# A change to a kernel

A Trainium2 kernel in raw Bass. Each change is traced through the code before it is run; then its result is given, and at the end why.

## The inputs

From the reference program:

~~~python
D_MODEL = 2048
BATCH = 1
SEQ = 256
DEPTH = 1
N_META = 16
D_ATTN = D_MODEL // 2
N_HEADS_SB = 16
HEAD_DIM_SB = D_ATTN // N_HEADS_SB
D_POOL = D_MODEL // 4
POOL_WINDOWS = (2, 4, 8, 16)
N_POOL_GROUPS = len(POOL_WINDOWS)
POOL_GROUP_DIM = D_POOL // N_POOL_GROUPS
D_CONV = D_MODEL // 4
CONV_WIDTH = 31
D_MIX = D_ATTN + D_POOL + D_CONV
D_IN_PROJ = 3 * D_ATTN + D_POOL + 2 * D_CONV
D_FF = ((8 * D_MODEL + 3 * 256 - 1) // (3 * 256)) * 256
BLOCK_Q = 128
EPS = 1e-6
kernel_name = "hybrid_stickbreak_pool_conformer_trunk"
_drawn_inputs = setup_inputs
def setup_inputs(seed: int = 0) -> dict:
    key = jax.random.key(seed)
    ks = jax.random.split(key, 20)
    f32 = jnp.float32
    def nrm(k, shape, scale):
        return jax.random.normal(k, shape, f32) * scale
    def gain(k, shape):
        return 1.0 + 0.05 * jax.random.normal(k, shape, f32)
    return {
        "x": nrm(ks[0], (BATCH, SEQ, D_MODEL), 1.0),
        "meta_tokens": nrm(ks[1], (N_META, D_MODEL), 1.0),
        "pre_mix_g": gain(ks[2], (DEPTH, D_MODEL)),
        "w_in": nrm(ks[3], (DEPTH, D_MODEL, D_IN_PROJ), D_MODEL ** -0.5),
        "w_pool": nrm(ks[4], (DEPTH, N_POOL_GROUPS, POOL_GROUP_DIM, POOL_GROUP_DIM), POOL_GROUP_DIM ** -0.5),
        "pool_scale": gain(ks[5], (DEPTH, D_POOL)),
        "w_dw": nrm(ks[6], (DEPTH, CONV_WIDTH, D_CONV), CONV_WIDTH ** -0.5),
        "b_dw": nrm(ks[7], (DEPTH, D_CONV), 0.02),
        "conv_ln_g": gain(ks[8], (DEPTH, D_CONV)),
        "conv_ln_b": nrm(ks[9], (DEPTH, D_CONV), 0.02),
        "w_pw": nrm(ks[10], (DEPTH, D_CONV, D_CONV), D_CONV ** -0.5),
        "mix_out_g": gain(ks[11], (DEPTH, D_MIX)),
        "w_out": nrm(ks[12], (DEPTH, D_MIX, D_MODEL), D_MIX ** -0.5),
        "post_mix_g": gain(ks[13], (DEPTH, D_MODEL)),
        "pre_ffn_g": gain(ks[14], (DEPTH, D_MODEL)),
        "w_gate": nrm(ks[15], (DEPTH, D_MODEL, D_FF), D_MODEL ** -0.5),
        "w_up": nrm(ks[16], (DEPTH, D_MODEL, D_FF), D_MODEL ** -0.5),
        "w_down": nrm(ks[17], (DEPTH, D_FF, D_MODEL), D_FF ** -0.5),
        "post_ffn_g": gain(ks[18], (DEPTH, D_MODEL)),
    }
def setup_inputs(seed=0):
    import zlib
    import numpy as np
    out = dict(_drawn_inputs(seed))
    spreads = {}
    factors = {'pool_scale': 2.684, 'b_dw': 3.513, 'conv_ln_b': 7.02}
    for name, (base, spread) in spreads.items():
        noise = np.random.default_rng([zlib.crc32(name.encode()), seed]).standard_normal(out[name].shape)
        drawn = base * np.exp(spread * noise) if base else spread * noise
        out[name] = __import__('jax').numpy.asarray(drawn.astype(out[name].dtype))
    for name, factor in factors.items():
        out[name] = (out[name] * factor).astype(out[name].dtype)
    return out
~~~

## The kernel

This version passes the check below. Parts that the changes do not touch are left out, as marked.

~~~python
from contextlib import ExitStack
import concourse.bass as bass
from concourse import mybir
F32 = mybir.dt.float32
F32R = mybir.dt.float32r
ALU = mybir.AluOpType
ACT = mybir.ActivationFunctionType
AX = mybir.AxisListType
P = 128
EPS = 1e-6
NEG = -1e30
WSLOTS = 4
CK = 4
# ... lines 14 to 20 stand in the diff
    META = meta.shape[0]
    TOK = META + SEQ
    NQ = SEQ // P
    KT = D // P
    TAPS, DC = w_dw.shape[1], w_dw.shape[2]
# ... lines 26 to 28 left out
    DH = 64
    FF = w_gate.shape[2]
    FT = FF // P
    CT = DC // P
    PT = DP // P
    KPAD = 3 * P
    GROUPS = DA // BLK
    HPG = BLK // DH
    assert NQ == 2 and P < TOK - P and TOK <= KPAD and PG == P
    Q_CONV = 0
    Q_POOL = Q_CONV + 4 * CK
    Q_ATT = Q_POOL + 2 * CK
    PER_G = 3 * CK
    Q_OUT = Q_ATT + GROUPS * PER_G
# ... lines 43 to 63 left out
    POOL_AT = Q_POOL + 2 * CK + LAG + 1
    TAP_ORDER = [(w, t) for pair in range(CT // 2) for w in range(TAPS) for t in (2 * pair, 2 * pair + 1)]
    TAPS_AT, n_taps = {}, 0
    for q in range(TAP_FROM, SC + PER_G + 4):
        many = 0 if q in (POOL_AT, POOL_AT + 1, pair_at(2) + SUMS + NEAR - 1) else 1 if q - NEAR in PAIR_AT else 2 if q + 1 - SUMS - NEAR in PAIR_AT else 4
        TAPS_AT[q] = range(n_taps, min(n_taps + many, len(TAP_ORDER)))
        n_taps = TAPS_AT[q].stop
# ... lines 71 to 76 stand in the diff
    PE_SSP = Q_POOL + 16
    PE_LNM = Q_TAPS + TAPS - 1
    PE_LNV = PE_LNM + 4
    PE_PW = PE_LNV + 9
    PE_SSC = PE_PW + 6
    PE_SSA = Q_OUT + 13
    X_AGAIN = Q_OUT + 14
    OUT_K = KT // 2
    SIDE_G = DN_OUT = D // DCOLS
    OUT_G = 2 * DN_OUT
    OC = OUT_K // 2
    KT0 = {True: DA // P, False: 0}
    pool_bank = [0, 5]
# ... lines 90 to 95 left out
    NG = NFG + DW
# ... lines 97 to 101 left out
    BEGIN = [Q_FFN + KT * g for g in range(NFG)] + [Q_DOWN + FT * n for n in range(DW)]
# ... lines 103 to 125 left out
    with ExitStack() as ctx:
        top = [(nc.sbuf_base + 63) // 64 * 64]
        def place(nbytes):
            at = top[0]
            top[0] += nbytes
            return at
        def sb_at(name, shape, dt, at):
            return nc.alloc_sbuf_tensor_at(name, shape, dt, offset=at)
# ... lines 134 to 155 left out
        xs = sb_at("xs", [P, NQ, D], F32, a_xt)
# ... lines 157 to 161 left out
        assert 32 * P * len(SEVEN_F) + 8 * DCOLS <= 4 * KT * SEQ and 24 * P * (len(SEVEN_U) - IN_U) <= 4 * KT * SEQ
        side = sb_at("side", [P, KT * SEQ], F32, a_y)
        a_c = place(4 * 1152)
        cst = sb_at("cst", [P, 1152], F32, a_c)
        cst_r = sb_at("cst_r", [P, 1152], F32R, a_c)
        a_ff = place(4 * FT * 2 * SEQ)
        ffn = sb_at("ffn", [P, FT, 2, SEQ], F32R, a_ff)
# ... lines 169 to 174 stand in the diff
            for d in dims:
                n *= d
            ap = tensor[:, at:at + n]
# ... lines 178 to 182 left out
        ident, c = carve(cst, 0, P)
        ones, c = carve(cst, c, P)
        NV = 3 * KT + PT + 3 * CT
        NB = NV - KT
        vec, c = carve(cst, c, NV)
        dw, c = carve(cst, c, TAPS * CT)
        eps, c = carve(cst, c, 1)
        ss0, c = carve(cst, c, 3)
        ssx, c = carve(cst, c, NQ, 2)
        ident_r, _ = carve(cst_r, c, P)
        blk, c = carve(cst, c, P)
        r0, c = carve(cst, c, 3)
# ... lines 195 to 204 left out
        V_PRE, V_MIX, V_FFN = 0, KT, 2 * KT
        V_PS, V_BDW = 3 * KT, 3 * KT + PT
        V_LNG, V_LNB = V_BDW + CT, V_BDW + 2 * CT
# ... lines 208 to 214 stand in the diff
        assert c <= KT * SEQ
        GP = TAPS - 1
        SM = TOK - META + (TOK - P) + (TOK - 2 * P)
        S0, S1, S2 = 0, TOK - META, TOK - META + TOK - P
        glu, c = carve(arena, 0, CT, GP + TOK)
        xsm = arena[:, c:c + D // MSEG]
# ... lines 221 to 228 left out
        qb, kb, vb, vT = [None] * 2, [None] * 2, [None] * 2, [None] * 2
# ... lines 230 to 232 left out
        a_s, e = carve(arena, e, 2, TOK)
        sg, e = carve(arena, e, 2, TOK)
        assert e - c <= 2 * SEQ + 4 * KPAD + 3 * BLK
        qb[0], c = carve(arena, c, 2, SEQ)
        kb[0], c = carve(arena, c, 2, KPAD)
        vb[0], c = carve(arena, c, 2, KPAD)
        vT[0], c = carve(arena, c, 3, BLK)
        over = c
        qb[1], c = carve(arena, c, 2, SEQ)
        kb[1], c = carve(arena, c, 2, KPAD)
        vb[1], c = carve(arena, c, 2, KPAD)
# ... lines 244 to 252 left out
        xr, e = carve(arena, over, 3, D)
        assert e <= c
        pu, e = carve(arena, over, PT, TOK)
# ... lines 256 to 259 left out
        yg, e = carve(arena, over, NQ, D)
        assert e <= AR
        xrow, e = carve(arena, 0, NQ, D)
        ps = ctx.enter_context(nc.psum_tensor("ps", [P, 8, 512], F32))
        def sem(name):
            return ctx.enter_context(nc.semaphore(name))
# ... lines 266 to 285 stand in the diff
        lnm_made, ln_cent, ln_sq, lnv_made, ln_r, ln_y, ln_act, pw_made, oc_done, ssc_made, rc_done, cn_done, \
            conv_hi, conv_lo = (sem(n) for n in ("lnm_made", "ln_cent", "ln_sq", "lnv_made", "ln_r", "ln_y", "ln_act",
                                                 "pw_made", "oc_done", "ssc_made", "rc_done", "cn_done",
                                                 "conv_hi", "conv_lo"))
        v_kept, q_kept, k_kept, vt_made, vt_kept = (
            sem("v_kept"), sem("q_kept"), sem("k_kept"), sem("vt_made"), sem("vt_kept"))
        z_made, zm_done, log_step, sp_done, sum_made, lw_done, wt_done, o_made, o_sq, o_hi, o_acc, o_lo = (
            sem(n) for n in ("z_made", "zm_done", "log_step", "sp_done", "sum_made", "lw_done", "wt_done", "o_made",
                             "o_sq", "o_hi", "o_acc", "o_lo"))
        ssa_made, ra_done, part_kept, out_half, y_done, y_sq, yg_done, ssr_done, r1_done = (
            sem(n) for n in ("ssa_made", "ra_done", "part_kept", "out_half", "y_done", "y_sq", "yg_done", "ssr_done",
# ... lines 297 to 328 left out
            if kt < CK:
                return ps[:, 4 + 2 * m + kt // 2, kt % 2 * P:(kt % 2 + 1) * P]
            return ps[:, 4 + kt % CK, m * P:(m + 1) * P]
# ... lines 332 to 340 stand in the diff
                    if not isinstance(q, int):
                        sp_eng.sem_inc(slot_free, 1)
                sp_eng.dma_start(raw[:, slot, :].rearrange("p (k n) -> p k n", k=kts),
                                 src[:, kt:kt + kts, bass.ds(n0, cols)]).then_inc(raw_landed[slot], 16)
            for i in range(2):
                for b, col in enumerate((C_A, C_GATE)):
# ... lines 347 to 352 stand in the diff
            with sp_eng.Fori(0, GROUPS) as g:
                for b, col in enumerate((2 * DA, 0, DA)):
                    for s in range(CK):
                        load(win_v, s * CK, col + g * BLK, g * PER_G + (Q_ATT + b * CK + s), s)
            for g in range(OUT_G):
                for s in range(OC):
                    q = Q_OUT + g * OC + s
# ... lines 360 to 380 left out
            for m in range(NQ):
                for cols in OUT_PIECES[m]:
                    n += 1
                    sp_eng.wait_ge(res_done, n)
                    sp_eng.dma_start(out_v[:, m, cols], acc_of(m, cols)).then_inc(stored, 16)
            sp_eng.wait_ge(stored, 16 * n)
        @block.gpsimd
        def _(pool):
            pool.memset(ident, 0.0).then_inc(const_step, 1)
            pool.memset(ones, 1.0).then_inc(const_step, 1)
            pool.memset(eps, EPS).then_inc(const_step, 1)
            pool.memset(negtri, -1.0).then_inc(const_step, 1)
            pool.memset(negones, -1.0).then_inc(const_step, 1)
# ... lines 394 to 399 stand in the diff
                               channel_multiplier=1).then_inc(blk_step, 1)
# ... lines 401 to 408 stand in the diff
                pool.affine_select(mask[:, at:at + n], mask[:, at:at + n], [[1, n]], ALU.is_gt, NEG, base=base,
                                   channel_multiplier=-1).then_inc(const_ready, 1)
            at = 0
            for v in (mix_out_g, pre_ffn_g, pool_scale, b_dw, conv_ln_g, conv_ln_b):
                n = v.shape[1] // P
# ... lines 414 to 428 stand in the diff
            pool.wait_ge(const_ready, 2)
            pool.tensor_copy(negtri_r, negtri).then_inc(signs_rounded, 1)
            pool.tensor_copy(negones_r, negones).then_inc(signs_rounded, 1)
            pool.wait_ge(glu_done, 2)
            pool.memset(kb[0][:, :, TOK:KPAD], 0.0).then_inc(pads0, 1)
            pool.memset(vb[0][:, :, TOK:KPAD], 0.0).then_inc(pads0, 1)
            pool.wait_ge(pm_done, NPG + 1)
            pool.tensor_tensor(sq4[:, 0:2, :], sq4[:, 0:2, :], sq4[:, 2:4, :], ALU.add).then_inc(tiles_added, 1)
            pool.wait_ge(tiles_added, 1)
            pool.tensor_tensor(sq4[:, 0, :], sq4[:, 0, :], sq4[:, 1, :], ALU.add).then_inc(tiles_added, 1)
            pool.wait_ge(pn_done, PT)
            pool.memset(kb[1][:, :, TOK:KPAD], 0.0).then_inc(pads_ready, 1)
# ... lines 441 to 454 left out
        def hi_view(ap):
            return ap.bitcast(F32)
        def x_turned(kt, lo=0, hi=SEQ):
            at = kt // XBANKS % 2 * SEQ
            return ps[:, 2 + kt % XBANKS, at + lo:at + hi]
        @block.scalar
        def _(act):
            def split_hi(q, slot, turn):
                act.wait_ge(raw_landed[slot], landed(q))
                if not isinstance(q, int) or q >= WSLOTS:
                    act.wait_ge(chunks_used, q - WSLOTS + 1)
                act.activation(w_hi[:, slot, :], raw[:, slot, :], ACT.Copy).then_inc(hi_done, 1)
            def split(q):
                split_hi(q, q % WSLOTS, q // WSLOTS)
            step = [0]
            def inv_rms(dst, src, n, done):
                act.activation(dst, src, ACT.Ln, bias=eps[0:dst.shape[0]], scale=1.0 / n).then_inc(log_step, 1)
                step[0] += 1
                act.wait_ge(log_step, step[0])
                act.activation(dst, dst, ACT.Exp, scale=-0.5).then_inc(done, 1)
# ... lines 475 to 516 stand in the diff
                    act.wait_ge(sp_done, pr)
                act.activation(lg, zm, ACT.Abs).then_inc(log_step, 1)
                step[0] += 1
                act.wait_ge(log_step, step[0])
                act.activation(lg, lg, ACT.Exp, scale=-1.0).then_inc(log_step, 1)
# ... lines 522 to 534 left out
            def y_squares(n, m):
# ... lines 536 to 538 left out
                act.activation(h2rows[:, NQ - 1, D - DCOLS:D], ysb[:, m, n * DCOLS:(n + 1) * DCOLS], ACT.Square,
                               accum_out=ssy[:, m, n:n + 1]).then_inc(y_sq, 1)
            for q in range(WSLOTS, Q_FFN):
                split(q)
# ... lines 543 to 545 left out
                if q == X_AGAIN:
                    act.wait_ge(o_lo, PAIRS)
# ... lines 548 to 590 stand in the diff
                    if g >= 2:
                        act.wait_ge(o_made, HPG // 2 * (g - 1))
                    for m in range(2):
                        act.copy(vT[g % 2][:, :, m * P:(m + 1) * P],
                                 ps[:, 5 + m, 0:KPAD].rearrange("p (k d) -> p k d", k=3)).then_inc(vt_kept, 1)
                if q - VALUES - LAG in PAIR_AT:
                    head_pair_out(PAIR_AT[q - VALUES - LAG])
                if q - NEAR in PAIR_AT:
                    soft(PAIR_AT[q - NEAR])
                if q == PE_MIX + LAG:
                    act.wait_ge(mix_made, 1)
                    for g in range(NPG):
                        act.activation(mf[:, g, :], ps[:, 5 + g // 2, (g % 2) * SEQ:(g % 2 + 1) * SEQ], ACT.Copy,
                                       scale=vec[:, V_PS + g:V_PS + g + 1]).then_inc(pm_done, 1)
# ... lines 605 to 765 left out
            for k, (m, j) in enumerate(QUARTERS):
# ... lines 767 to 771 left out
                if j == 1:
                    act.wait_ge(sst_done, m + 1)
                    inv_rms(rd[:, m:m + 1], sst[:, m:m + 1], D, rd_done)
        @block.vector
        def _(dve):
            def split_lo(q, slot):
                dve.wait_ge(hi_done, q + 1)
                dve.tensor_tensor(w_lo[:, slot, :], raw[:, slot, :], hi_view(w_hi[:, slot, :]),
# ... lines 780 to 814 stand in the diff
                dve.tensor_tensor(zm, ps[:, 5:7, 0:SM], mask2, ALU.add).then_inc(zm_done, 1)
            def softplus(pr):
                dve.wait_ge(lg_done, pr + 1)
                dve.scalar_tensor_tensor(sp, zm, 0.0, lg, ALU.max, ALU.add).then_inc(sp_done, 1)
            def softplus_split(pr):
# ... lines 820 to 822 left out
                dve.tensor_tensor(sp_lo, sp, hi_view(sp_hi), ALU.subtract).then_inc(sp_lo_done, 1)
# ... lines 824 to 848 left out
            def gained(n, m):
                cols = slice(n * DCOLS, (n + 1) * DCOLS)
# ... lines 851 to 855 left out
            def rows(m, n):
                cols = slice(n * DCOLS, (n + 1) * DCOLS)
# ... lines 858 to 861 left out
            def first_input_lo(m, *kts):
                for kt in kts:
                    dve.wait_ge(h2_hi, CK * m + kt // 2 * 2 + 2)
                    cols = slice(m * P, (m + 1) * P)
                    dve.scalar_tensor_tensor(uf[:, kt, 1, cols], turned_at(kt, m), vec[:, V_FFN + kt:V_FFN + kt + 1],
                                             hi_view(uf[:, kt, 0, cols]), ALU.mult, ALU.subtract).then_inc(h2_lo, 1)
            def input_lo(*kts):
                for kt in kts:
                    dve.wait_ge(h2_hi, CK + kt + 1)
                    dve.scalar_tensor_tensor(uf[:, kt, 1, :], ps[:, 4 + kt % CK, 0:SEQ],
                                             vec[:, V_FFN + kt:V_FFN + kt + 1], hi_view(uf[:, kt, 0, :]),
                                             ALU.mult, ALU.subtract).then_inc(h2_lo, 1)
            for q in range(WSLOTS, Q_FFN):
# ... lines 875 to 889 stand in the diff
                        dve.wait_ge(vec_done, 2)
                        dve.wait_ge(pads_ready, 1)
                        dve.wait_ge(glu_done, 1)
                    if n == 2 * TAPS:
                        dve.wait_ge(glu_done, 2)
                    src = glu[:, t, META + w:META + w + SEQ]
                    tap = dw[:, w * CT + t:w * CT + t + 1]
                    if w == 0:
                        dve.tensor_scalar(cy[:, t, :], src, tap, vec[:, V_BDW + t:V_BDW + t + 1],
                                          ALU.mult, ALU.add).then_inc(tap_done, 1)
# ... lines 900 to 906 left out
                if q == POOL_AT:
                    dve.wait_ge(pu_kept, 2)
                    src = pu
                    for n in range(NPG):
                        d = 1 << n
                        lo = 2 * d - 1
                        dst = (pw0, pw1)[n % 2]
# ... lines 914 to 1174 left out
        def _(pe):
            def products(q, slot, kts, rhs, outs, first, last, one_bank):
                pe.wait_ge(lo_done, q + 1)
                for k, kt in enumerate(kts):
                    x_hi, x_lo = rhs(kt)
                    for m in range(2):
# ... lines 1181 to 1185 left out
                        mm = pe.matmul(outs[m], w_lo[:, slot, at], x_hi, start=False,
                                       stop=last and k == len(kts) - 1, skip_group_check=True)
                mm.then_inc(chunks_used, 1)
            def pairs(q, slot, kts, fresh, bank, first, last):
                pe.wait_ge(lo_done, q + 1)
                for k, kt in enumerate(kts):
                    if fresh:
                        pe.wait_ge(h2_lo, kt + 1)
                    for m in range(2):
# ... lines 1195 to 1197 left out
                        mm = pe.matmul(ps[:, bank + m, 0:SEQ], w_lo[:, slot, at], u[:, kt, 0, 0:SEQ], start=False,
# ... lines 1199 to 1208 left out
            def column_sums(dst, srcs, made):
                for n, s in enumerate(srcs):
                    mm = pe.matmul(dst, ones, s, start=n == 0, stop=n == len(srcs) - 1)
                mm.then_inc(made, 1)
            def keep_warm(n):
                for _ in range(n):
# ... lines 1215 to 1262 stand in the diff
                    pe.wait_ge(vec_landed, 16 * 7)
# ... lines 1264 to 1274 stand in the diff
                        at = slice(k * BLK + m * P, k * BLK + (m + 1) * P)
                        pe.matmul(outs[m], w_hi[:, q, at], x_hi, start=kt == 0, stop=False, skip_group_check=True)
                        pe.matmul(outs[m], w_hi[:, q, at], x_lo, start=False, stop=False, skip_group_check=True)
                        mm = pe.matmul(outs[m], w_lo[:, q, at], x_hi, start=False, stop=kt == KT - 1,
# ... lines 1279 to 1286 stand in the diff
                    pe.wait_ge(u_lo, (s + 1) * CK)
                    products(q0 + s, s, range(s * CK, (s + 1) * CK), lambda kt: normed(kt, lo), outs,
                             s == 0, s == CK - 1, one_bank)
            for i in range(2):
                if i:
                    pe.wait_ge(a_kept, i)
                    proj(i * 2 * CK + Q_CONV, wide(0))
# ... lines 1294 to 1300 stand in the diff
            proj(Q_POOL + CK, wide(pool_bank[1]))
            tiles_of = ((S0, META), (S1, P), (S2, 2 * P))
            def scores(pr):
                g, t = 2 * pr // HPG, 2 * pr % HPG // 2
                pe.wait_ge(k_kept, g + 1)
                pe.wait_ge(q_kept, g + 1)
# ... lines 1307 to 1311 left out
                for k, (at, t0) in enumerate(tiles_of):
                    for e in range(2):
                        half = slice(e * DH, e * DH + DH)
                        mm = pe.matmul(ps[:, 5 + e, at:at + TOK - t0], kb[g % 2][half, t, k * P:(k + 1) * P],
                                       qb[g % 2][half, t, t0 - META:SEQ], start=k == 0, stop=k == 2,
                                       skip_group_check=True)
# ... lines 1318 to 1349 left out
            def side_work(q):
# ... lines 1351 to 1387 left out
                if q in (PE_PW, PE_PW + 1):
# ... lines 1389 to 1391 left out
                    for m in range(2):
                        d0 = (2 * b + m) * P
                        for t in range(CT):
                            mm = pe.matmul(ps[:, b, m * SEQ:(m + 1) * SEQ], wpw[:, t, d0:d0 + P], mf[:, t, :],
                                           start=t == 0, stop=t == CT - 1)
                    mm.then_inc(pw_made, 1)
                if q == PE_SSC:
                    pe.wait_ge(tiles_added, 8)
                    pe.wait_ge(v_kept, GROUPS)
                    column_sums(ps[:, 2, 0:SEQ], [sq4[:, 0, :]], ssc_made)
                if q == PE_SSA:
                    pe.wait_ge(o_acc, DA // P)
                    pe.wait_ge(o_lo, DA // P)
                    pe.wait_ge(q_kept, GROUPS)
                    for m in range(NQ):
                        mm = pe.matmul(ps[:, 4, m:m + 1], acc_o[:, m * P:(m + 1) * P], ones[:, 0:1], start=True, stop=True)
                    mm.then_inc(ssa_made, 1)
            for g in range(GROUPS):
# ... lines 1410 to 1416 stand in the diff
                        if g:
                            pe.wait_ge(q_kept, g)
                    if b == 2:
                        pe.wait_ge(pu_kept, 1)
                        if g:
                            pe.wait_ge(k_kept, g)
# ... lines 1423 to 1426 left out
                    for s in range(CK):
                        side_work(q0 + s)
                        lo = META if b == 1 else 0
# ... lines 1430 to 1600 left out
~~~

## The check

Each version is built for the chip and then run in the instruction-level simulator with its race detector on. The run must end, and the outputs must be finite and agree with the reference within bounds. A version can fail by a data race, a semaphore race, a deadlock, NaN or inf, wrong values, a read of memory that it has not written, or a refusal by the build. The simulator fills memory that was never written with NaN and refuses most reads of bytes that still belong to an earlier tile.

## Change 1, to the kernel above

~~~diff
--- before.py
+++ after.py
@@ -14,7 +14,7 @@
 BLK = 256
 DCOLS = 512
 LAG = 3
-WARM_LOAD, WARM_SUM, WARM_ROWS, WARM_FFN = 9, 5, 19, 23
+WARM_LOAD, WARM_ROWS = 9, 10
 def build_trunk(nc, x, meta, pre_mix_g, w_in, w_pool, pool_scale, w_dw, b_dw, conv_ln_g, conv_ln_b, w_pw,
                 mix_out_g, w_out, post_mix_g, pre_ffn_g, w_gate, w_up, w_down, post_ffn_g, out):
     _, SEQ, D = x.shape
@@ -71,6 +71,8 @@
     assert n_taps == len(TAP_ORDER)
     VEC_AT = CK
     HALF, QUART = D // 2, D // 4
+    R_AT = VEC_AT + 1
+    R_KEPT = R_AT + LAG
     MSEG = P // META
     XBANKS = 6
     PE_MIX = Q_POOL + 12
@@ -169,6 +171,7 @@
         AR = (FT - KT) * 2 * SEQ
         arena = sb_at("arena", [P, AR], F32, a_ff + 4 * KT * 2 * SEQ)
         arena_r = sb_at("arena_r", [P, AR], F32R, a_ff + 4 * KT * 2 * SEQ)
+        rb = sb_at("rb", [P, TOK], F32, place(4 * TOK))[:, :]
         assert top[0] <= nc.sbuf_usable_end
         def carve(tensor, at, *dims):
             n = 1
@@ -208,7 +211,8 @@
         wpw, c = carve(side, 0, CT, DC)
         wpl, c = carve(side, c, NPG, PG)
         sq4, c = carve(side, c, CT, SEQ)
-        xmt = sq4[:, 0, :].rearrange("p (k t) -> p k t", k=KT)
+        r_diag = sq4[:, 2, :].rearrange("p (m t) -> p m t", m=NQ)
+        r_meta = sq4[:, 3, 0:META]
         xmg = sq4[:, 1, :].rearrange("p (k t) -> p k t", k=KT)
         acc_o, c = carve(side, c, SEQ)
         sq_o, c = carve(side, c, SEQ)
@@ -266,20 +270,21 @@
         slot_free = sem("slot_free")
         raw_landed = [sem(f"raw_landed{s}") for s in range(WSLOTS)]
         hi_done, lo_done, chunks_used = sem("hi_done"), sem("lo_done"), sem("chunks_used")
-        x_landed = [sem(f"x_landed{m}") for m in range(3)]
+        x_landed, meta_landed = [sem(f"x_landed{c}") for c in range(CK)], sem("meta_landed")
         grow_landed, vec_landed, sw_landed, gbc_landed, stored = (
             sem("grow_landed"), sem("vec_landed"), sem("sw_landed"), sem("gbc_landed"), sem("stored"))
         const_step, const_ready, pads_ready, pads0, lg_done = (
             sem("const_step"), sem("const_ready"), sem("pads_ready"), sem("pads0"), sem("lg_done"))
         signs_rounded, sp_hi_done, sp_lo_done = sem("signs_rounded"), sem("sp_hi_done"), sem("sp_lo_done")
-        ss_dve, ss_act, r0_done, xs_dve, xs_act = (
-            sem("ss_dve"), sem("ss_act"), sem("r0_done"), sem("xs_dve"), sem("xs_act"))
-        blk_step, ssm_made, meta_turned, meta_kept, meta_done = (
-            sem(n) for n in ("blk_step", "ssm_made", "meta_turned", "meta_kept", "meta_done"))
+        ss_dve, ss_act, r0_done, rd_step, rb_made, rb_done = (
+            sem(n) for n in ("ss_dve", "ss_act", "r0_done", "rd_step", "rb_made", "rb_done"))
+        blk_step, ssm_made, meta_turned, meta_done = (
+            sem(n) for n in ("blk_step", "ssm_made", "meta_turned", "meta_done"))
         grow_turned, grow_done, vec_turned, vec_done, u_made, u_hi, u_lo = (
             sem("grow_turned"), sem("grow_done"), sem("vec_turned"), sem("vec_done"), sem("u_made"), sem("u_hi"),
             sem("u_lo"))
-        a_kept, gate_sig, glu_done, tap_done = sem("a_kept"), sem("gate_sig"), sem("glu_done"), sem("tap_done")
+        a_kept, gate_kept, gate_sig, glu_done, tap_done = (
+            sem(n) for n in ("a_kept", "gate_kept", "gate_sig", "glu_done", "tap_done"))
         pu_kept, pool_step, mix_made, pm_done, ssp_made, rp_done, pn_done, pool_hi, pool_lo = (
             sem("pu_kept"), sem("pool_step"), sem("mix_made"), sem("pm_done"), sem("ssp_made"), sem("rp_done"),
             sem("pn_done"), sem("pool_hi"), sem("pool_lo"))
@@ -332,9 +337,8 @@
         block = ctx.enter_context(nc.Block())
         @block.sync
         def _(sp_eng):
-            sp_eng.dma_start(xr[:, 2, 0:D // MSEG], meta.rearrange("t (s c) -> (t s) c", s=MSEG)).then_inc(x_landed[2], 16)
-            for m in range(NQ):
-                sp_eng.dma_start(xr[:, m, :], x[0, m * P:(m + 1) * P, :]).then_inc(x_landed[m], 16)
+            sp_eng.dma_start(xr[:, 2, 0:D // MSEG], meta.rearrange("t (s c) -> (t s) c", s=MSEG)).then_inc(meta_landed, 16)
+            x_rows = x[0].rearrange("(m p) d -> p m d", p=P)
             def load(src, kt, n0, q, slot, kts=CK, cols=BLK, wait=True):
                 if wait:
                     sp_eng.wait_ge(lo_done, q - WSLOTS + 1)
@@ -347,6 +351,9 @@
                     for s in range(CK):
                         q = Q_CONV + (2 * i + b) * CK + s
                         load(win_v, s * CK, col + i * BLK, q, s, wait=q >= WSLOTS)
+                        if q < CK:
+                            cols = slice(s * QUART, (s + 1) * QUART)
+                            sp_eng.dma_start(xr[:, 0:NQ, cols], x_rows[:, :, cols]).then_inc(x_landed[s], 16)
             with sp_eng.Fori(0, 2) as i:
                 for s in range(CK):
                     load(win_v, s * CK, C_POOL + i * BLK, i * CK + (Q_POOL + s), s)
@@ -394,6 +401,8 @@
             pool.memset(mask, 0.0).then_inc(const_step, 1)
             pool.memset(blk, 1.0).then_inc(blk_step, 1)
             pool.wait_ge(const_step, 6)
+            pool.affine_select(ident, ident, [[-1, P]], ALU.not_equal, 1.0, base=0,
+                               channel_multiplier=1).then_inc(const_ready, 1)
             pool.wait_ge(blk_step, 1)
             blk3 = blk.rearrange("p (t s) -> p t s", s=MSEG)
             pool.affine_select(blk3, blk3, [[-MSEG, META], [0, MSEG]], ALU.is_ge, 0.0, base=0,
@@ -401,8 +410,6 @@
             pool.wait_ge(blk_step, 2)
             pool.affine_select(blk3, blk3, [[MSEG, META], [0, MSEG]], ALU.is_ge, 0.0, base=MSEG - 1,
                                channel_multiplier=-1).then_inc(blk_step, 1)
-            pool.affine_select(ident, ident, [[-1, P]], ALU.not_equal, 1.0, base=0,
-                               channel_multiplier=1).then_inc(const_ready, 1)
             pool.affine_select(negtri, negtri, [[-1, P]], ALU.is_ge, 0.0, base=0,
                                channel_multiplier=1).then_inc(const_ready, 1)
             for at, n, base in ((S0, P - META, META), (S1, P, 0), (S2, TOK - 2 * P, 0)):
@@ -414,15 +421,7 @@
                 pool.dma_start(vrow[at:at + n, :], v.rearrange("a (c p) -> (a c) p", p=P)).then_inc(vec_landed, 16)
                 at += n
             pool.dma_start(drow[0:TAPS * CT, :], w_dw.rearrange("a w (c p) -> (a w c) p", p=P)).then_inc(vec_landed, 16)
-            pool.wait_ge(meta_kept, 1)
-            pool.wait_ge(grow_done, 1)
-            gains = vec[:, V_PRE:V_PRE + KT].rearrange("p (k a) -> p k a", a=1).to_broadcast([P, KT, META])
-            pool.tensor_tensor(xmg, xmt, gains, ALU.mult).then_inc(meta_done, 1)
-            pool.wait_ge(meta_done, 1)
-            pool.tensor_copy(u[:, :, 0, 0:META], xmg).then_inc(meta_done, 1)
-            pool.wait_ge(meta_done, 2)
-            pool.tensor_tensor(u[:, :, 1, 0:META], xmg, u[:, :, 0, 0:META].bitcast(F32), ALU.subtract).then_inc(meta_done, 1)
-            pool.wait_ge(x_landed[1], 16)
+            pool.wait_ge(x_landed[CK - 1], 16)
             pool.dma_start(wpl, w_pool.rearrange("a g c d -> c (a g) d")).then_inc(sw_landed, 16)
             pool.dma_start(wpw, w_pw.rearrange("a (c p) n -> p (a c) n", p=P)).then_inc(sw_landed, 16)
             pool.memset(glu[:, :, 0:GP], 0.0).then_inc(pads_ready, 1)
@@ -475,42 +474,23 @@
             act.dma_start(grow[0:KT, :], pre_mix_g.rearrange("a (c p) -> (a c) p", p=P)).then_inc(grow_landed, 16)
             act.preload_act_table_set("natural_log_exp_and_others")
             act.wait_ge(const_step, 6)
-            act.wait_ge(x_landed[2], 16)
+            act.wait_ge(meta_landed, 16)
             act.activation(xsm, xr[:, 2, 0:D // MSEG], ACT.Square, accum_out=ss0[:, 2:3]).then_inc(ss_act, 1)
-            act.wait_ge(ssm_made, 1)
-            inv_rms(r0[:, 2:3], ps[:, 3, 0:1], D, r0_done)
-            act.wait_ge(r0_done, 1)
-            act.activation(xsm, xr[:, 2, 0:D // MSEG], ACT.Copy, scale=r0[:, 2:3]).then_inc(xs_act, 1)
             act.wait_ge(grow_turned, 1)
             act.copy(vec[:, 0:KT], ps[:, 0, 0:KT]).then_inc(grow_done, 1)
-            act.wait_ge(meta_turned, 1)
-            act.copy(xmt.rearrange("p (s h) t -> p s h t", h=2),
-                     ps[:, 0, SEQ:2 * SEQ].rearrange("p (h t s) -> p s h t", h=2, s=MSEG)).then_inc(meta_kept, 1)
-            for m in range(NQ):
-                act.wait_ge(x_landed[m], 16)
+            act.wait_ge(ssm_made, 1)
+            inv_rms(r0[:, 2:3], ps[:, 6, 0:1], D, r0_done)
+            def row_halves(m):
                 act.activation(xs[:, m, HALF:D], xr[:, m, HALF:D], ACT.Square, accum_out=ssx[:, m, 1:2]).then_inc(ss_act, 1)
-                act.wait_ge(ss_dve, 2 * m + 2)
-                inv_rms(r0[:, m:m + 1], ss0[:, m:m + 1], D, r0_done)
-            def scaled(m, n):
-                cols = slice(n * QUART, (n + 1) * QUART)
-                act.activation(xs[:, m, cols], xr[:, m, cols], ACT.Copy, scale=r0[:, m:m + 1]).then_inc(xs_act, 1)
             def input_tiles(kts):
                 for kt in kts:
                     act.wait_ge(u_made, kt + 1)
                     act.activation(u[:, kt, 0, META:TOK], x_turned(kt), ACT.Copy,
                                    scale=vec[:, V_PRE + kt:V_PRE + kt + 1]).then_inc(u_hi, 1)
-            split(0)
-            act.wait_ge(r0_done, 3)
-            scaled(1, 1)
             act.wait_ge(grow_done, 1)
-            input_tiles(range(0, 6))
-            split(1)
-            input_tiles(range(6, 10))
-            split(2)
-            scaled(1, 3)
-            input_tiles(range(10, 14))
-            split(3)
-            input_tiles(range(14, 16))
+            for c in range(CK):
+                split(c)
+                input_tiles(range(c * CK, (c + 1) * CK))
             def soft(pr):
                 act.wait_ge(zm_done, pr + 1)
                 if pr:
@@ -548,43 +528,24 @@
                     for m in range(NQ):
                         act.dma_start(xrow[:, m, :], x[0, m * P:(m + 1) * P, :]).then_inc(x_again, 16)
                     act.dma_start(gmix[:, :], post_mix_g.to_broadcast([P, D])).then_inc(gmix_landed, 16)
+                if q == WSLOTS:
+                    for m in range(NQ):
+                        row_halves(m)
+                if q == WSLOTS + 1:
+                    act.wait_ge(ss_dve, NQ + 1)
+                    inv_rms(r0[:, 0:NQ], ss0[:, 0:NQ], D, r0_done)
+                if q == R_KEPT:
+                    act.wait_ge(rb_made, 1)
+                    act.copy(rb, ps[:, 4, 0:TOK]).then_inc(rb_done, 1)
                 if q == VEC_AT + LAG:
                     act.wait_ge(vec_turned, 1)
                     act.copy(vec[:, KT:NV], ps[:, 7, 0:NB]).then_inc(vec_done, 1)
                     act.copy(dw, ps[:, 7, P:P + TAPS * CT]).then_inc(vec_done, 1)
                 for i in range(2):
-                    if e == Q_CONV + 2 * i * CK + CK - 1:
-                        act.wait_ge(chunks_used, e + 1)
-                        if i:
-                            act.wait_ge(glu_done, 1)
-                        act.copy(a_s, ps[:, 0:2, 0:TOK]).then_inc(a_kept, 1)
                     if e == Q_CONV + 2 * i * CK + 2 * CK - 1:
-                        act.wait_ge(chunks_used, e + 1)
-                        act.activation(sg, ps[:, 2:4, 0:TOK], ACT.Sigmoid).then_inc(gate_sig, 1)
+                        act.wait_ge(gate_kept, i + 1)
+                        act.activation(sg, sg, ACT.Sigmoid).then_inc(gate_sig, 1)
                         act.preload_act_table_set("natural_log_exp_and_others")
-                    if e == Q_POOL + (i + 1) * CK - 1:
-                        act.wait_ge(chunks_used, e + 1)
-                        b = pool_bank[i]
-                        act.copy(pu[:, 2 * i:2 * i + 2, :], ps[:, b:b + 2, 0:TOK]).then_inc(pu_kept, 1)
-                if Q_ATT <= e < Q_OUT:
-                    g, b = (e - Q_ATT) // PER_G, (e - Q_ATT) % PER_G
-                    if b % CK == CK - 1:
-                        act.wait_ge(chunks_used, e + 1)
-                        if b < CK:
-                            if g == 1:
-                                act.wait_ge(pads_ready, 3)
-                            if g >= 2:
-                                act.wait_ge(vt_made, g - 1)
-                            act.copy(vb[g % 2][:, :, 0:TOK], ps[:, 2:4, 0:TOK]).then_inc(v_kept, 1)
-                        elif b < 2 * CK:
-                            if g >= 2:
-                                act.wait_ge(z_made, HPG // 2 * (g - 1))
-                            act.mul(qb[g % 2], ps[:, 4, :].rearrange("p (m t) -> p m t", m=2),
-                                    DH ** -0.5).then_inc(q_kept, 1)
-                        else:
-                            if g >= 2:
-                                act.wait_ge(z_made, HPG // 2 * (g - 1))
-                            act.copy(kb[g % 2][:, :, 0:TOK], ps[:, 0:2, 0:TOK]).then_inc(k_kept, 1)
                 if q - LAG in VT_AT:
                     g = VT_AT[q - LAG]
                     act.wait_ge(vt_made, g + 1)
@@ -780,35 +741,41 @@
                                   ALU.subtract).then_inc(lo_done, 1)
             def split(q):
                 split_lo(q, q % WSLOTS)
-            for m in range(NQ):
-                dve.wait_ge(x_landed[m], 16)
-                dve.scalar_tensor_tensor(xs[:, m, 0:HALF], xr[:, m, 0:HALF], 1.0, xr[:, m, 0:HALF], ALU.mult, ALU.mult,
-                                         accum_out=ssx[:, m, 0:1]).then_inc(ss_dve, 1)
-                dve.wait_ge(ss_dve, 2 * m + 1)
-                dve.wait_ge(ss_act, m + 2)
-                dve.tensor_tensor(ss0[:, m:m + 1], ssx[:, m, 0:1], ssx[:, m, 1:2], ALU.add).then_inc(ss_dve, 1)
-            def scaled(m, lo, hi):
-                dve.tensor_scalar(xs[:, m, lo:hi], xr[:, m, lo:hi], r0[:, m:m + 1], None, ALU.mult).then_inc(xs_dve, 1)
+            dve.wait_ge(meta_turned, 1)
+            dve.wait_ge(grow_done, 1)
+            gains = vec[:, V_PRE:V_PRE + KT].rearrange("p (s h a) -> p s h a", h=2, a=1).to_broadcast([P, MSEG, 2, META])
+            dve.tensor_tensor(xmg.rearrange("p (s h) t -> p s h t", h=2),
+                              ps[:, 7, 0:SEQ].rearrange("p (h t s) -> p s h t", h=2, s=MSEG), gains,
+                              ALU.mult).then_inc(meta_done, 1)
+            dve.wait_ge(meta_done, 1)
+            dve.tensor_copy(u[:, :, 0, 0:META], xmg).then_inc(meta_done, 1)
+            dve.wait_ge(meta_done, 2)
+            dve.tensor_tensor(u[:, :, 1, 0:META], xmg, hi_view(u[:, :, 0, 0:META]), ALU.subtract).then_inc(meta_done, 1)
+            def row_halves():
+                for m in range(NQ):
+                    dve.scalar_tensor_tensor(xs[:, m, 0:HALF], xr[:, m, 0:HALF], 1.0, xr[:, m, 0:HALF], ALU.mult, ALU.mult,
+                                             accum_out=ssx[:, m, 0:1]).then_inc(ss_dve, 1)
+                dve.wait_ge(ss_dve, NQ)
+                dve.wait_ge(ss_act, NQ + 1)
+                dve.tensor_tensor(ss0[:, 0:NQ], ssx[:, :, 0], ssx[:, :, 1], ALU.add).then_inc(ss_dve, 1)
+            def token_diagonals():
+                dve.wait_ge(r0_done, 2)
+                dve.tensor_scalar(r_meta, blk.rearrange("p (t s) -> p t s", s=MSEG)[:, :, 0], r0[:, 2:3], 1.0 / MSEG,
+                                  ALU.mult, ALU.mult).then_inc(rd_step, 1)
+                for m in range(NQ):
+                    dve.tensor_scalar(r_diag[:, m, :], ident, r0[:, m:m + 1], None, ALU.mult).then_inc(rd_step, 1)
+            r_both = rb.rearrange("p (a t) -> p a t", a=1).to_broadcast([P, 2, TOK])
+            r_x = rb[:, META:TOK].rearrange("p (a t) -> p a t", a=1).to_broadcast([P, 2, SEQ])
+            def scaled_out(dst, bank, done):
+                dve.tensor_tensor(dst, ps[:, bank:bank + 2, 0:TOK], r_both, ALU.mult).then_inc(done, 1)
             def input_tiles(kts):
                 for kt in kts:
                     dve.wait_ge(u_hi, kt + 1)
                     dve.scalar_tensor_tensor(u[:, kt, 1, META:TOK], x_turned(kt), vec[:, V_PRE + kt:V_PRE + kt + 1],
                                              hi_view(u[:, kt, 0, META:TOK]), ALU.mult, ALU.subtract).then_inc(u_lo, 1)
-            dve.wait_ge(r0_done, 2)
-            scaled(0, 0, HALF)
-            dve.wait_ge(r0_done, 3)
-            scaled(1, 0, QUART)
-            scaled(0, HALF, D)
-            split(0)
-            input_tiles(range(0, 2))
-            scaled(1, HALF, 3 * QUART)
-            input_tiles(range(2, 6))
-            split(1)
-            input_tiles(range(6, 10))
-            split(2)
-            input_tiles(range(10, 14))
-            split(3)
-            input_tiles(range(14, 16))
+            for c in range(CK):
+                split(c)
+                input_tiles(range(c * CK, (c + 1) * CK))
             mask2 = mask.rearrange("p (a t) -> p a t", a=1).to_broadcast([P, 2, SM])
             def masked(pr):
                 dve.wait_ge(z_made, pr + 1)
@@ -875,15 +842,51 @@
                 if q - SUMS - NEAR in PAIR_AT:
                     log_weights(PAIR_AT[q - SUMS - NEAR])
                 split(q)
+                e = q - WSLOTS
+                if q == WSLOTS:
+                    row_halves()
+                if q == WSLOTS + 1:
+                    token_diagonals()
+                for i in range(2):
+                    if q == (R_KEPT if i == 0 else Q_CONV + 3 * CK - 1 + WSLOTS):
+                        dve.wait_ge(rb_done, 1)
+                        dve.wait_ge(chunks_used, Q_CONV + 2 * i * CK + CK)
+                        if i:
+                            dve.wait_ge(glu_done, 1)
+                        scaled_out(a_s, 0, a_kept)
+                    if e == Q_CONV + 2 * i * CK + 2 * CK:
+                        dve.wait_ge(a_kept, i + 1)
+                        dve.wait_ge(gate_sig, i + 1)
+                        dve.tensor_tensor(glu[:, 2 * i:2 * i + 2, GP:GP + TOK], a_s, sg, ALU.mult).then_inc(glu_done, 1)
+                    if e == Q_CONV + 2 * i * CK + 2 * CK - 1:
+                        dve.wait_ge(chunks_used, e + 1)
+                        if i:
+                            dve.wait_ge(glu_done, 1)
+                        scaled_out(sg, 2, gate_kept)
+                    if e == Q_POOL + (i + 1) * CK - 1:
+                        dve.wait_ge(chunks_used, e + 1)
+                        scaled_out(pu[:, 2 * i:2 * i + 2, :], pool_bank[i], pu_kept)
+                if Q_ATT <= e < Q_OUT and (e - Q_ATT) % CK == CK - 1:
+                    g, b = (e - Q_ATT) // PER_G, (e - Q_ATT) % PER_G // CK
+                    dve.wait_ge(chunks_used, e + 1)
+                    if b == 0:
+                        if g == 1:
+                            dve.wait_ge(pads_ready, 3)
+                        if g >= 2:
+                            dve.wait_ge(vt_made, g - 1)
+                        scaled_out(vb[g % 2][:, :, 0:TOK], 2, v_kept)
+                    else:
+                        if g >= 2:
+                            dve.wait_ge(z_made, HPG // 2 * (g - 1))
+                        if b == 1:
+                            dve.scalar_tensor_tensor(qb[g % 2], ps[:, 4, :].rearrange("p (m t) -> p m t", m=2), DH ** -0.5,
+                                                     r_x, ALU.mult, ALU.mult).then_inc(q_kept, 1)
+                        else:
+                            scaled_out(kb[g % 2][:, :, 0:TOK], 0, k_kept)
                 if q - NEAR in PAIR_AT:
                     masked(PAIR_AT[q - NEAR])
                 if q - VALUES - LAG in PAIR_AT:
                     head_pair_out(PAIR_AT[q - VALUES - LAG])
-                for i in range(2):
-                    if q - 4 == Q_CONV + 2 * i * CK + 2 * CK - 1:
-                        dve.wait_ge(a_kept, i + 1)
-                        dve.wait_ge(gate_sig, i + 1)
-                        dve.tensor_tensor(glu[:, 2 * i:2 * i + 2, GP:GP + TOK], a_s, sg, ALU.mult).then_inc(glu_done, 1)
                 for n in TAPS_AT.get(q, ()):
                     w, t = TAP_ORDER[n]
                     if n == 0:
@@ -1215,48 +1218,28 @@
                     pe.matmul(ps[:, 1, 0:P], ones, ones, start=True, stop=True)
             pe.wait_ge(const_step, 2)
             keep_warm(WARM_LOAD)
-            pe.wait_ge(blk_step, 3)
-            pe.wait_ge(ss_act, 1)
-            pe.matmul(ps[:, 3, 0:1], blk, ss0[:, 2:3], start=True, stop=True).then_inc(ssm_made, 1)
-            keep_warm(WARM_SUM)
             pe.wait_ge(const_ready, 1)
             pe.wait_ge(grow_landed, 16)
             pe.transpose(ps[:, 0, 0:KT], grow[0:KT, :], ident[0:KT, 0:KT]).then_inc(grow_turned, 1)
-            pe.wait_ge(xs_act, 1)
-            pe.wait_ge(grow_done, 1)
+            pe.wait_ge(meta_landed, 16)
             for h in range(2):
-                mm = pe.transpose(ps[:, 0, SEQ + h * P:SEQ + (h + 1) * P], xsm[:, h * P:(h + 1) * P], ident)
+                mm = pe.transpose(ps[:, 7, h * P:(h + 1) * P], xr[:, 2, h * P:(h + 1) * P], ident)
             mm.then_inc(meta_turned, 1)
+            pe.wait_ge(blk_step, 3)
+            pe.wait_ge(ss_act, 1)
+            pe.matmul(ps[:, 6, 0:1], blk, ss0[:, 2:3], start=True, stop=True).then_inc(ssm_made, 1)
             keep_warm(WARM_ROWS)
-            def turn_rows(m, kts):
-                for kt in kts:
-                    if m == 0:
-                        pe.wait_ge(xs_dve, 1 if kt < KT // 2 else 3)
-                        if kt >= 2 * XBANKS:
-                            pe.wait_ge(u_lo, kt - XBANKS + 1)
-                    else:
-                        if kt < CK:
-                            pe.wait_ge(xs_dve, 2)
-                        elif kt < KT // 2:
-                            pe.wait_ge(xs_act, 2)
-                        elif kt < 3 * CK:
-                            pe.wait_ge(xs_dve, 4)
-                        else:
-                            pe.wait_ge(xs_act, 3)
-                        if kt >= XBANKS:
-                            pe.wait_ge(u_lo, kt - XBANKS + 1)
-                    mm = pe.transpose(x_turned(kt, m * P, (m + 1) * P), xs[:, m, kt * P:(kt + 1) * P], ident)
-                    if m == 1:
-                        mm.then_inc(u_made, 1)
+            def turn_rows(c):
+                pe.wait_ge(x_landed[c], 16)
+                for kt in range(c * CK, (c + 1) * CK):
+                    if kt >= XBANKS:
+                        pe.wait_ge(u_lo, kt - XBANKS + 1)
+                    for m in range(NQ):
+                        mm = pe.transpose(x_turned(kt, m * P, (m + 1) * P), xr[:, m, kt * P:(kt + 1) * P], ident)
+                    mm.then_inc(u_made, 1)
+            turn_rows(0)
+            pe.wait_ge(meta_done, 3)
             pe.wait_ge(r0_done, 1)
-            turn_rows(0, range(0, 8))
-            turn_rows(1, range(0, 2))
-            turn_rows(0, range(8, 12))
-            turn_rows(1, range(2, 6))
-            pe.wait_ge(meta_kept, 1)
-            pe.wait_ge(meta_done, 3)
-            LATER = {0: [(1, range(6, 10))], 1: [(1, range(10, 12)), (0, range(12, 14)), (1, range(12, 14))],
-                     2: [(0, range(14, 16)), (1, range(14, 16))]}
             def early_work(q):
                 if q == VEC_AT:
                     pe.wait_ge(u_lo, KT)
@@ -1264,11 +1247,20 @@
                     pe.transpose(ps[:, 7, 0:NB], vrow[0:NB, :], ident[0:NB, 0:NB])
                     pe.transpose(ps[:, 7, P:P + TAPS * CT], drow[0:TAPS * CT, :],
                                  ident[0:TAPS * CT, 0:TAPS * CT]).then_inc(vec_turned, 1)
+                if q == R_AT:
+                    pe.wait_ge(rd_step, NQ + 1)
+                    pe.matmul(ps[:, 4, 0:META], ones, r_meta, start=True, stop=True, skip_group_check=True)
+                    for m in range(NQ):
+                        mm = pe.matmul(ps[:, 4, META + m * P:META + (m + 1) * P], ones, r_diag[:, m, :],
+                                       start=True, stop=True, skip_group_check=True)
+                    mm.then_inc(rb_made, 1)
             def first_proj(outs):
                 for kt in range(KT):
                     q, k = kt // CK, kt % CK
                     if k == 0:
                         pe.wait_ge(lo_done, q + 1)
+                    if k == CK - 1 and q < CK - 1:
+                        turn_rows(q + 1)
                     pe.wait_ge(u_lo, kt + 1)
                     x_hi, x_lo = normed(kt)
                     for m in range(2):
@@ -1279,8 +1271,6 @@
                                        skip_group_check=True)
                     if k == CK - 1:
                         mm.then_inc(chunks_used, 1)
-                        for m, kts in LATER.get(q, ()):
-                            turn_rows(m, kts)
             def proj(q0, outs, one_bank=False, lo=0):
                 for s in range(CK):
                     early_work(q0 + s)
@@ -1294,7 +1284,7 @@
                 else:
                     first_proj(wide(0))
                 if i:
-                    pe.wait_ge(gate_sig, i)
+                    pe.wait_ge(gate_kept, i)
                 proj(i * 2 * CK + (Q_CONV + CK), wide(2))
             pe.wait_ge(a_kept, 2)
             proj(Q_POOL, wide(0))
@@ -1410,7 +1400,7 @@
                 for b, outs in enumerate((wide(2), two(4), wide(0))):
                     q0 = Q_ATT + g * PER_G + b * CK
                     if b == 0:
-                        pe.wait_ge(gate_sig, 2)
+                        pe.wait_ge(gate_kept, 2)
                         if g:
                             pe.wait_ge(v_kept, g)
                     if b == 1:
~~~

### Trace

1. Hunks in order.
- Constants: `WARM_SUM` and `WARM_FFN` go, `WARM_ROWS` 19 to 10. `R_AT` = 5, `R_KEPT` = 8.
- `rb` [P, 272] F32 is added in SBUF. `r_diag` and `r_meta` are laid on `sq4[:, 2]` and `sq4[:, 3]`; `xmt` goes.
- Semaphores: four `x_landed`, `meta_landed`, `rd_step`, `rb_made`, `rb_done`, `gate_kept`; `xs_dve`, `xs_act`, `meta_kept` go.
- SP: x arrives as four column quarters between the first four weight loads.
- Pool: `ident` is made before `blk` is shaped; the meta work leaves; the `x_landed` wait index changes.
- Act: row scaling and projection evictions leave; row squares, token rms and the `rb` copy come at q = 4, 5, 8; sigmoid works in place on `sg`.
- DVE: meta gain and split, row squares, diagonals, and all projection evictions multiplied by `rb`.
- PE: raw rows are transposed by quarter; `rb` is built in bank 4; gate waits use `gate_kept`.

2. Start of PE. `ident` is the first `const_ready` increment, and PE waits 1. Grow goes to bank 0 and meta to bank 7 columns 0:256 after `meta_landed`. The block sum goes to bank 6 column 0 after `blk_step` 3 and `ss_act` 1. Act waits `grow_turned`, copies, then waits `ssm_made`; PE issues them in that order, so there is no cycle. `pe.wait_ge(grow_done, 1)` was removed: can the first projection overwrite bank 0 before Act reads it? PE waits `meta_done` 3, and DVE waited `grow_done` 1 before its first meta instruction. That closes it.

3. Meta layout. Partition t*8+s holds columns s*256..+255 of token t. After the transpose, half h and column t*8+s hold feature s*256+h*128+p, so kt = 2s+h. The view `"p (h t s) -> p s h t"` and `gains` `"p (s h a)"` both use that order. Each operand has three free dimensions, and only one input is in PSUM, on VectorE. The split waits `meta_done` 1 and 2 between its steps.

4. x transposes. Quarter c holds columns 512c..512c+511, which are kt 4c..4c+3. kt 0..3 use banks 2..5. kt 4 takes bank 6 and kt 5 bank 7, with no `u_lo` wait. Are those banks free? `turn_rows(1)` comes inside `first_proj`, after `pe.wait_ge(meta_done, 3)` and `pe.wait_ge(r0_done, 1)`, so both readers are finished. kt 6 returns to bank 2 columns 256:512 after `u_lo` 1. kt 12 returns to columns 0:256 after `u_lo` 7. kt 15 needs `u_lo` 10.

5. Deadlock in the first stage? At kt = 3 PE calls `turn_rows(1)`, needing `u_lo` 2 at kt 7; tiles 0..3 need only `u_made` 4 and split(0). At kt = 7 the next call needs at most `u_lo` 6, from tiles 4..7 already turned. At kt = 11 it needs `u_lo` 10, from tiles 8..9. SP loads 0..3 have `wait=False`, so all four quarters are issued. The chain moves.

6. Statistics. Act q=4: `split(4)`, two squares, `ss_act` 3. DVE q=4: two squares give `ss_dve` 2, then the add after `ss_act` 3 gives 3. Act q=5 waits `ss_dve` 3 and makes `r0_done` 2. DVE q=5 waits 2 and makes three `rd_step`. PE at chunk 5 waits 3. Act's split(5) wants `chunks_used` 2, already reached. No cycle. Every x row is still intact: `pu` lies on `xr`, but DVE writes it first at q=23, after the `ss_act` 3 wait and the transposes.

7. Is `rb` right? `r_meta` column t holds r_t/8 on eight partitions and zero elsewhere; `ones` sums them to r_t. `r_diag` sums to r of row token t. Columns 0:16, 16:144 and 144:272 of bank 4 are covered, 272 in all. Bank 4's last `x_turned` read ended before the `u_lo` KT wait at chunk 4. `blk` and `ident` reach DVE through `ssm_made` and `r0_done`. Row scale commutes with each projection, and the gain stays in u, so a*r, sigmoid(gate*r), q*r/8, k*r and v*r are the original values. `r_x` drops the META columns, matching q's tokens.

8. Conv evictions. q=8: Act copies `rb` after `rb_made`; DVE waits `rb_done` 1 and `chunks_used` 4, reads banks 0-1, `a_kept` 1. PE at chunk 8 waits it. q=11: DVE waits `chunks_used` 8, `gate_kept` 1; Act then runs the sigmoid. q=12: DVE split(12) needs Act's q=12 split, after the sigmoid; then `gate_sig` 1, `glu_done` 1. q=15: `chunks_used` 12 and `glu_done` 1 before `a_s` is rewritten. q=19: `chunks_used` 16, `glu_done` 1 before `sg` is rewritten. q=20: glu 2. PE waits `gate_kept` 1 at chunk 12 and `a_kept` 2 at chunk 16, both produced without those chunks.

9. The glu product moved from q=11 to q=12 on DVE. Tap 0 waits `glu_done` 1 on the same queue. If `TAP_FROM` were 11, DVE would block itself for ever. Its line is left out. At q=12 the glu block stands before the taps, so 12 or later works. Tap 62 at up to four per trip comes at least 15 trips after the start, past q=20. This place remains open only on an unseen constant.

10. Pool and attention evictions. pu: q=23 and q=27, with `POOL_AT` = 28. Bank 0 is released to PE by `pu_kept` 1 before b==2. v for g=0 is at q=31: likely `vb[0]` lies over `a_s`/`sg`. DVE waits `chunks_used` 28, which follows its own lo_done after the second glu, so that read is behind it. For g=1 `pads_ready` 3 is waited at q=43; the producer of `pn_done` is left out, but the old Act wait at the same q equally held DVE's split(44). For g>=2, `vt_made` g-1 and `z_made` 2(g-1) concern a group two back. These waits now stand before `masked` in the same trip; the group gap of 24 chunks leaves room, though `PAIR_AT` is left out.

11. Same-memory neighbours. `xs` squares now come at q=4. Act's half is ordered to DVE by `ss_act` 3. `sq4` is next used by the pool norm, behind `rb_done` through DVE. Act's `rb` copy reads bank 4 before PE's q projection reuses it, since PE waited `a_kept`. The kept Pool pad memsets wait `glu_done` 2, still after DVE's read of `a_s`.

12. Build. `rb` adds 1088 bytes; the total cannot be formed because placements are left out, and the assert on `sbuf_usable_end` decides. The net gain in semaphores is small against the 256 on the core that the Trainium skill's overview gives, of which some are reserved. Removed names do not occur in any printed remaining line; `WARM_FFN` had no printed use.

13. Weighing. Nothing printed fails. The riskiest new access is the transposes of kt 4 and 5 into banks 6 and 7, closed by the waits on `r0_done` 1 and `meta_done` 3; the next is DVE's write of `a_s` and `sg`, closed by `glu_done` 1. The remaining risks are `TAP_FROM`, a space limit and unseen waits in the attention schedule. The forecast is a pass, with a deadlock the likeliest alternative.

Verdict before the run: it passes the check (chance of passing: 76 in 100).

### Result

The version passed the check. It also gave the right result on a Trainium2 chip.

## Why change 1 passed

A near version failed with a data race:

~~~text
PsumBankConflict: PSUM bank conflict (core 0): Activation READ(ps) and the earlier PE WRITE(ps) both use PSUM bank 0, partitions 0-31, and nothing orders them: the earlier instruction is PE instruction #12 and engine Activation is only synchronized with PE instructions through #10.
Prior Instruction I-5540 :  PE Matmult out=[dt.float32@ps_set+384:[[4096, 128], [1, 128]]] in=[dt.float32@cst_69_set:[[1152, 128], [1, 128]], dt.float32@arena_72_set+11224:[[14336, 128], [1, 128]]] start_tensor_calc=True stop_tensor_calc=True is_transpose=True tile_size=(128, 128) tile_position=(0, 0)  update:S[meta_turned]++1
[cut]
~~~

From that version to this one:

~~~diff
--- before.py
+++ after.py
@@ -479,4 +479,6 @@
             act.wait_ge(grow_turned, 1)
             act.copy(vec[:, 0:KT], ps[:, 0, 0:KT]).then_inc(grow_done, 1)
+            act.wait_ge(ssm_made, 1)
+            inv_rms(r0[:, 2:3], ps[:, 6, 0:1], D, r0_done)
             def row_halves(m):
                 act.activation(xs[:, m, HALF:D], xr[:, m, HALF:D], ACT.Square, accum_out=ssx[:, m, 1:2]).then_inc(ss_act, 1)
@@ -490,6 +492,4 @@
                 split(c)
                 input_tiles(range(c * CK, (c + 1) * CK))
-            act.wait_ge(ssm_made, 1)
-            inv_rms(r0[:, 2:3], ps[:, 1, SEQ + P:SEQ + P + 1], D, r0_done)
             def soft(pr):
                 act.wait_ge(zm_done, pr + 1)
@@ -746,5 +746,5 @@
             gains = vec[:, V_PRE:V_PRE + KT].rearrange("p (s h a) -> p s h a", h=2, a=1).to_broadcast([P, MSEG, 2, META])
             dve.tensor_tensor(xmg.rearrange("p (s h) t -> p s h t", h=2),
-                              ps[:, 0, SEQ:2 * SEQ].rearrange("p (h t s) -> p s h t", h=2, s=MSEG), gains,
+                              ps[:, 7, 0:SEQ].rearrange("p (h t s) -> p s h t", h=2, s=MSEG), gains,
                               ALU.mult).then_inc(meta_done, 1)
             dve.wait_ge(meta_done, 1)
@@ -1224,10 +1224,10 @@
             pe.wait_ge(meta_landed, 16)
             for h in range(2):
-                mm = pe.transpose(ps[:, 0, SEQ + h * P:SEQ + (h + 1) * P], xr[:, 2, h * P:(h + 1) * P], ident)
+                mm = pe.transpose(ps[:, 7, h * P:(h + 1) * P], xr[:, 2, h * P:(h + 1) * P], ident)
             mm.then_inc(meta_turned, 1)
-            keep_warm(WARM_ROWS)
             pe.wait_ge(blk_step, 3)
             pe.wait_ge(ss_act, 1)
-            pe.matmul(ps[:, 1, SEQ + P:SEQ + P + 1], blk, ss0[:, 2:3], start=True, stop=True).then_inc(ssm_made, 1)
+            pe.matmul(ps[:, 6, 0:1], blk, ss0[:, 2:3], start=True, stop=True).then_inc(ssm_made, 1)
+            keep_warm(WARM_ROWS)
             def turn_rows(c):
                 pe.wait_ge(x_landed[c], 16)
@@ -1240,4 +1240,5 @@
             turn_rows(0)
             pe.wait_ge(meta_done, 3)
+            pe.wait_ge(r0_done, 1)
             def early_work(q):
                 if q == VEC_AT:
~~~

The easiest break is at the start of PE. The change drops `pe.wait_ge(grow_done, 1)` before the meta transposes, so they may run while Act's `act.copy(vec[:, 0:KT], ps[:, 0, 0:KT])` still reads bank 0. Here that is harmless, because the output is `ps[:, 7, h * P:(h + 1) * P]`, another bank.

The near version wrote `ps[:, 0, SEQ + h * P:SEQ + (h + 1) * P]`. Its message names a PE transpose at `ps_set+384` (h = 1, updating `meta_turned`) against an Activation read of bank 0 that is synchronized only through PE #10. Nine `WARM_LOAD` matmuls and the grow transpose make ten PE instructions, and the meta transposes are #11 and #12, so that read is the gains copy, which waits only `grow_turned`. Disjoint columns do not help: the Trainium skill's PSUM page says two engines on one bank and quadrant collide at any address. The old kernel also used bank 0, protected by the dropped wait.

Bank 7 and bank 6 (the block sum) are then reused by tiles 5 and 4. `pe.wait_ge(meta_done, 3)` and `pe.wait_ge(r0_done, 1)` stand before `first_proj` calls `turn_rows(1)`, so both readers are finished. `meta_done` 3 also implies `grow_done` 1, which frees bank 0 for the projection.

The arithmetic holds because the per-token factor commutes with each projection and is applied through `rb` as the banks are evicted.

The trace in hindsight. The forecast was right. Step 4 decided most of it: banks 6 and 7 are reused only after `r0_done` 1 and `meta_done` 3. Step 2 saw the dropped `grow_done` wait but asked only about the first projection. It placed meta in bank 7 without saying that this choice is what keeps PE off Act's bank 0 read, the very race of the near version.

Recounting finds no false number. Step 10's "`vb[0]` lies over `a_s`/`sg`" rests on a left-out carve start; by the whole carves `vb[0]` lies over the end of `sg` only, and `a_s` lies under `qb[0]` and `kb[0]`. Steps 9, 10 and 12 left `TAP_FROM`, `PAIR_AT` and the space total open; the pass settles that none of them breaks this version.

To carry over. When a change drops a wait between a TensorE write and another engine's PSUM read, compare the banks of every TensorE write up to the next wait that covers that read, and not only the columns or the first projection.
